# A change to a kernel

A Trainium2 kernel in raw Bass. Each change is traced through the code before it is run; then its result is given, and at the end why.

## The inputs

From the reference program:

~~~python
D_MODEL = 1024
BATCH = 1
SEQ = 256
DEPTH = 2
MEM_TOKENS = 256
GRID_W = 64
A_HEADS = 4
A_HEAD_DIM = D_MODEL // 8
A_WIDTH = A_HEADS * A_HEAD_DIM
A_CONV = 5
A_CHUNK = 128
B_HEADS = 8
B_HEAD_DIM = D_MODEL // 16
B_WIDTH = B_HEADS * B_HEAD_DIM
NA_ROWS = 8
NA_COLS = 16
C_HEADS = 8
C_HEAD_DIM = D_MODEL // 16
C_WIDTH = C_HEADS * 2 * C_HEAD_DIM
Q_BLOCK = 128
X_HEADS = 4
X_HEAD_DIM = D_MODEL // X_HEADS
FFN_HIDDEN = -(-8 * D_MODEL // (3 * 256)) * 256
ROPE_THETA = 10000.0
LN_EPS = 1e-5
DEEPNORM_ALPHA = (2 * DEPTH) ** 0.25
DEEPNORM_BETA = (8 * DEPTH) ** -0.25
N_EVEN = (DEPTH + 1) // 2
N_ODD = DEPTH // 2
EVEN_IN = 4 * A_WIDTH + 4 * A_HEADS + 3 * B_WIDTH
STATE_NEG = -1e30
MEM_LEN = 256
BLOCK_Q = 128
H_A = 8
DH_A = 64
DC_A = 128
H_IDX = 8
DH_IDX = 64
TOPK_MAX = 256
H_SB = 8
DH_SB = 64
C_CONV = 512
CONV_W = 3
W_A = H_A * DH_A
W_SB = H_SB * DH_SB
W_BRANCH = 512
N_BRANCH = 3
H_X = 4
DH_X = 128
D_FF = 2816
N_BUCKETS = 32
MAX_DISTANCE = 128
N_LN = 4
def setup_inputs(seed=0):
    out = dict(first_inputs(seed))
    for name, value in second_inputs(seed + 1).items():
        if name != "x":
            out[name + "_2"] = value
    return out
def setup_inputs(seed=0):
    import zlib
    import numpy as np
    out = dict(_drawn_inputs(seed))
    spreads = {}
    factors = {'even_rpb': 8.0,
     'odd_lambda': 6.864,
     'odd_subln_g': 7.336,
     'b_gate_2': 8.0,
     'kv_norm_g_2': 8.0,
     'rel_bias_2': 8.0}
    for name, (base, spread) in spreads.items():
        noise = np.random.default_rng([zlib.crc32(name.encode()), seed]).standard_normal(out[name].shape)
        drawn = base * np.exp(spread * noise) if base else spread * noise
        out[name] = __import__('jax').numpy.asarray(drawn.astype(out[name].dtype))
    for name, factor in factors.items():
        out[name] = (out[name] * factor).astype(out[name].dtype)
    return out
~~~

## The kernel

This version passes the check below. Parts that the changes do not touch are left out, as marked.

~~~python
from contextlib import ExitStack
import numpy as np
import concourse.bass as bass
from concourse import mybir
F32 = mybir.dt.float32
F32R = mybir.dt.float32r
ALU = mybir.AluOpType
ACT = mybir.ActivationFunctionType
AX = mybir.AxisListType.X
P = 128
D = 1024
KC = D // P
S = 256
TB = S // P
TILE = 2048
RAW, PARTS = 3, 3
# ... lines 17 to 19 left out
EPS = 1e-5
# ... lines 21 to 27 left out
CONST = {}
# ... lines 29 to 34 left out
def shape_constants():
# ... lines 36 to 45 left out
    rot = np.zeros((P, P))
# ... lines 47 to 54 left out
    c["cos"] = np.tile(np.cos(ang), (4, 1))
    c["sin"] = np.tile(np.sin(ang), (4, 1))
# ... lines 57 to 70 left out
def program(nc, ctx, A, out, LAST=14):
    def sb(name, shape, dt=F32, on=None):
        return (on or ctx).enter_context(nc.sbuf_tensor(name, shape, dt))
    def sem(name):
        return ctx.enter_context(nc.semaphore(name))
    x = sb("x", [P, TB, D])
    z = sb("z", [P, TB, D])
    xh = sb("xh", [P, KC, S], F32R)
    xl = sb("xl", [P, KC, S], F32R)
# ... lines 80 to 85 left out
    oh = sb("oh", [P, KC, S], F32R)
    ol = sb("ol", [P, KC, S], F32R)
# ... lines 88 to 91 left out
    ident = sb("ident", [P, P])
    ones = sb("ones", [P, P])
    prob = sb("prob", [P, 2, 512])
    probT = sb("probT", [P, 2, 512])
    logit = sb("logit", [P, 2, 512])
# ... lines 97 to 144 left out
    oc = sb("oc", [P, 640], F32, st)
    rq = sb("rq", [P, 16, S], F32, st)
    rt = sb("rt", [P, 3, 512], F32, st)
    rs = sb("rs", [P, 2, 512], F32, st)
    dv = sb("dv", [P, TB, D], F32, st)
    lamt = sb("lamt", [P, 4, 64], F32, st)
    lam = sb("lam", [P, 8], F32, st)
    on = sb("on", [P, 8, TB, P], F32, st)
    osq = sb("osq", [P, 2, TB * P], F32, st)
    oss = sb("oss", [P, 3, 8 * TB], F32, st)
# ... lines 155 to 184 left out
    ps = [ctx.enter_context(nc.psum_tensor(f"bank{b}", [P, 512], F32)) for b in range(8)]
# ... lines 186 to 190 left out
    def sig(name):
        if name not in named:
            named[name] = sem(name)
        return named[name]
    weight_tiles = []
    where = {}
    uses = [0] * 8
    given = [0] * 8
    turn = {"acc": 0, "work": 0}
    halves = {}
    def result(name):
        b, n, _, _ = where[name]
        return ps[b], b, n
    SUB = []
    for layer in range(2):
        for kind in (("even", "odd")[layer], "cross", "ffn"):
            SUB.append((kind, 1, layer, 0))
    for layer in range(2):
        for kind, which in (("ffn", 0), ("merge", 0), ("cross", 0), ("ffn", 1)):
# ... lines 210 to 215 stand in the diff
        if block_no == 1:
            return A["ffn_w_gu"][layer], A["ffn_w_down"][layer]
        return A["ffn_w_in_2"][layer, which], A["ffn_w_out_2"][layer, which]
    def norm_of(j):
        kind, blk, layer, which = SUB[j]
        if blk == 1:
            return A["ln_g"][layer, j % 3], A["ln_b"][layer, j % 3], 1.0
        n = (j - 6) % 4
        return A["ln_g_2"][layer, n], A["ln_b_2"][layer, n], 0.5 if kind == "ffn" else 1.0
    def cross_of(blk, layer):
        if blk == 1:
            return A["mem"][0], A["mem_wq"][layer], A["mem_wkv"][layer], A["mem_wo"][layer], 2
        return A["mem_2"][0], A["xa_wq_2"][layer], A["xa_wkv_2"][layer], A["xa_wo_2"][layer], 1
    def cross_after(j):
        return j + 1 < LAST and SUB[j + 1][0] == "cross"
    half_names, copies, in_banks, mem_start = [], [], [], {}
    def await_halves(eng, n):
        eng.wait_ge(sig("part_high"), n)
        b, _, _, freed = where[half_names[n - 1]] if in_banks[n - 1] else (None,) * 4
# ... lines 235 to 240 left out
    def _(pe):
        owed = [0]
        counted = [0]
        def mm(o, a, b, start, stop, full=None, transpose=False):
            ins = pe.transpose(o, a, b) if transpose else pe.matmul(o, a, b, start=start, stop=stop)
            if full is not None:
                bank = where[full][0]
                where[full][2] = min(len(weight_tiles) - 1, counted[0])
                ins.then_inc(bank_full[bank], 1)
            elif owed[0]:
                ins.then_inc(sig("weights_used"), owed[0])
                counted[0] += owed[0]
                owed[0] = 0
        def take(name, ring="work", frees=1):
            b = turn[ring] % 4 + (4 if ring == "work" else 0)
            turn[ring] += 1
            if given[b]:
                pe.wait_ge(bank_free[b], given[b])
            given[b] += frees
            uses[b] += 1
            assert name not in where, name
            where[name] = [b, uses[b], 0, given[b]]
            return ps[b]
        def await_read(*names):
            for name in names:
                pe.wait_ge(bank_free[where[name][0]], where[name][3])
        def weights(pieces, nk):
            n = len(weight_tiles)
            w = sum(piece.shape[-1] for piece in pieces)
            weight_tiles.append((pieces, nk, w))
            pe.wait_ge(sig("w_high"), n + 1)
            pe.wait_ge(sig("w_low"), n + 1)
            s = n % PARTS
            return (wh[:, s, 0:nk * w].rearrange("p (k c) -> p k c", k=nk),
                    wl[:, s, 0:nk * w].rearrange("p (k c) -> p k c", k=nk))
        def three(o, ah, al, bh, bl, first, last, full=None):
            mm(o, ah, bl, first, False)
            mm(o, al, bh, False, False)
            mm(o, ah, bh, False, last, full)
        def parts(name, in_bank=True):
            halves[name] = len(halves)
            half_names.append(name)
            copies.append((copies[-1] if copies else 0) + (not in_bank))
            in_banks.append(in_bank)
        def await_parts(n=None):
            await_halves(pe, len(halves) if n is None else n)
        def proj_T(name, pieces, nk, sh, sl, k0=0, ring="work", frees=1, entry=False):
            h, l = weights(pieces, nk)
            o = take(name, ring, frees)
            for m in range(2):
                for k in range(nk):
                    if entry and m == 0 and k % 4 == 0:
                        await_parts(len(halves) - 1 + k // 4)
                    c = slice(m * P, m * P + P)
# ... lines 295 to 307 stand in the diff
                        tok = slice(t * P, t * P + P)
                        last = k0 + k == k_total - 1
                        three(o[t][:, 0:width], sh[:, k0 + k, tok], sl[:, k0 + k, tok], h[:, k, :], l[:, k, :],
                              k0 + k == 0, last, names[t] if last else None)
                owed[0] += 1
        def to_T(name, src, ring="work"):
            o = take(name, ring)
            for c in range(4):
                mm(o[:, c * P:c * P + P], src[:, c * P:c * P + P], ident[:, :], True, True,
                   name if c == 3 else None, transpose=True)
        def x_to_T(i, blocks=range(TB)):
            for t in blocks:
                if i == 0:
                    pe.wait_ge(sig("x_loaded"), 16)
                for half in range(2):
# ... lines 323 to 325 left out
                    parts(("xT", i, t, half))
        def mem_to_T(j):
            mem_no[0] += 1
            pe.wait_ge(sig("mem_loaded"), 16 * mem_no[0])
            for t in range(TB):
                for half in range(2):
                    to_T(("memT", j, t, half), mem_n[:, t, half * 512:half * 512 + 512])
                    parts(("memT", j, t, half))
        def y_tile(j, W, half, k0, kc):
            if k0 == 0:
                for t in range(TB):
                    take(("y", j, t, half), "acc")
            return weights([W[k0 * P:min(k0 + 4, kc) * P, half * 512:half * 512 + 512]], min(4, kc - k0))
        def y_products(j, t, half, k0, kc, sh, sl, tile):
            h, l = tile
            name = ("y", j, t, half)
            o = ps[where[name][0]]
            for k in range(k0, min(k0 + 4, kc)):
                tok = slice(t * P, t * P + P)
                three(o[:, :], sh[:, k, tok], sl[:, k, tok], h[:, k - k0, :], l[:, k - k0, :], k == 0, k == kc - 1,
                      name if k == kc - 1 else None)
        def y_step(j, W, half, k0, kc, sh, sl):
            tile = y_tile(j, W, half, k0, kc)
            for t in range(TB):
                y_products(j, t, half, k0, kc, sh, sl, tile)
            owed[0] += 1
        def out_proj(j, W, kc, sh, sl, need=None, steps=None):
            if steps is None:
                steps = [(half, k0) for half in range(2) for k0 in range(0, kc, 4)]
            held = 0 if cross_after(j) else 3 if kc > KC else 2
            for half, k0 in steps[:len(steps) - held]:
                if need:
                    need(min(k0 + 4, kc))
                y_step(j, W, half, k0, kc, sh, sl)
                if half == 0 and k0 + 4 >= kc and cross_after(j):
                    mem_start[j + 1] = len(halves)
                    mem_to_T(j + 1)
            tiles = []
            for half, k0 in steps[len(steps) - held:]:
                if need:
                    need(min(k0 + 4, kc))
                tiles.append(y_tile(j, W, half, k0, kc))
                y_products(j, 0, half, k0, kc, sh, sl, tiles[-1])
            for i, (half, k0) in enumerate(steps[len(steps) - held:]):
                if i == held - 1 and j + 1 < LAST:
                    x_to_T(j + 1, [0])
                y_products(j, 1, half, k0, kc, sh, sl, tiles[i])
                owed[0] += 1
            if cross_after(j):
                cross_kv(j + 1)
            elif j + 1 < LAST:
                x_to_T(j + 1, [1])
        def gate_tile(l_, k):
            n, i = divmod(k, 3)
            c0 = 4296 + 1024 * i + n * S
            proj_T(("bgate", l_, n, i), [A["w_mix_in_2"][l_][:, c0:c0 + S]], KC, xh, xl)
        def conv_tile(l_, i):
            what, c0 = (("cc", 3272), ("ch", 3784), ("cb", 2760))[i % 3]
# ... lines 384 to 387 left out
        def cross_kv(j):
            _, blk, layer, _ = SUB[j]
            _, _, wkv, _, c = cross_of(blk, layer)
            await_parts()
# ... lines 392 to 397 left out
        def transposed_probs(u, src):
            pe.wait_ge(sig("prob_ready"), unit[0] + u + 1)
            name = ("T", unit[0] + u)
            o = take(name)
            for kb in range(TB):
                for t in range(TB):
                    mm(o[:, kb * S + t * P:kb * S + t * P + P], src(t, kb), ident[:, :], True, True,
                       name if kb == 1 and t == 1 else None, transpose=True)
        def cross(j):
            _, blk, layer, _ = SUB[j]
            _, wq, _, wo, c = cross_of(blk, layer)
            await_parts()
# ... lines 410 to 414 left out
            steps = [(half, k0) for k0 in range(0, 4 * c, 4) for half in range(2)]
            for t in range(4 + 3):
# ... lines 417 to 428 left out
                if c == 2 and t == 5:
                    await_parts(base + 2)
                    y_step(j, wo, *steps[0], 4 * c, oh, ol)
                if t >= 3:
                    u = t - 3
                    await_read(("T", unit[0] + u))
# ... lines 435 to 444 left out
            await_parts()
            out_proj(j, wo, 4 * c, oh, ol, steps=steps[2:] if c == 2 else steps)
        def ffn(j):
# ... lines 448 to 454 left out
            out_proj(j, wdown, HC, hh, hl, need=lambda k: await_parts(base + (k + 1) // 2))
        def even(j):
            W = A["even_w_in"][0]
            await_parts()
# ... lines 459 to 533 left out
            for t in range(TB):
                for d in range(2):
                    await_read(("ST", d, t))
                    o = take(("num", d, t), "acc")
                    for hd in range(4):
                        mm(o[:, hd * P:hd * P + P], smT[:, d, t, hd, :], av[:, t, hd, 0:P], True, True,
                           ("num", d, t) if hd == 3 else None)
            await_read(("bq", 0), ("bq", 1), ("bk", 0), ("bk", 1), ("bv", 0), ("bv", 1))
            def score(u):
                r = slice(64 * (u % 2), 64 * (u % 2) + 64)
                o = take(("S", unit[0] + u))
                for tb in range(TB):
                    mm(o[:, tb * S:tb * S + S], bq[r, u // 2, tb * P:tb * P + P], bk[r, u // 2, :], True, True,
                       ("S", unit[0] + u) if tb == 1 else None)
            for t in range(TB):
                pe.wait_ge(sig("mlstm_out"), t + 1)
                to_T(("hT", t), logit[:, t, :])
                parts(("aT", t), in_bank=False)
            mlstm_parts = len(halves)
            for t in range(8 + 3):
                if 2 <= t < 10:
                    u = t - 2
                    transposed_probs(u, lambda tb, kb: prob[:, u % 2, tb * S + kb * P:tb * S + kb * P + P])
                if t < 8:
                    score(t)
                if t in (1, 3):
                    await_parts(mlstm_parts)
                    y_step(j, A["even_w_out"][0], t // 2, 0, KC, oh, ol)
                if t >= 3:
                    u = t - 3
                    await_read(("T", unit[0] + u))
                    heads_out(("O", unit[0] + u - u % 2), u, lambda kb: bv[:, kb, u * 64:u * 64 + 64],
                              lambda kb: probT[:, u % 2, kb * S:kb * S + S], "work")
            unit[0] += 8
            await_parts()
            out_proj(j, A["even_w_out"][0], KC, oh, ol, steps=[(0, 4), (1, 4)])
        def heads_out(name, u, v_of, p_of, ring="acc"):
            o = take(name, ring) if u % 2 == 0 else ps[where[name][0]]
            r = slice(64 * (u % 2), 64 * (u % 2) + 64)
            for kb in range(TB):
                mm(o[r, 0:S], v_of(kb), p_of(kb), kb == 0, kb == 1, name if u % 2 and kb == 1 else None)
            if u % 2:
# ... lines 576 to 625 stand in the diff
            await_parts()
            proj_N([("ckv", l_, t) for t in range(TB)], W, 512, P, KC, xh, xl)
            h, l = weights([W[:, 1152:1216], W[:, 1152:1216], W[:, 1216:1224]], KC)
            o = take(("ik", l_))
            for k in range(KC):
                three(o[:, 0:S], h[:, k, 0:P], l[:, k, 0:P], xh[:, k, :], xl[:, k, :], k == 0, k == KC - 1,
                      ("ik", l_) if k == KC - 1 else None)
            o = take(("iw", l_))
            for t in range(TB):
                for k in range(KC):
                    tok = slice(t * P, t * P + P)
                    three(o[:, t * 8:t * 8 + 8], xh[:, k, tok], xl[:, k, tok], h[:, k, P:P + 8], l[:, k, P:P + 8],
                          k == 0, k == KC - 1, ("iw", l_) if t == 1 and k == KC - 1 else None)
            owed[0] += 1
            for n in range(2):
                proj_T(("iq", l_, n), [W[:, 640 + n * S:640 + n * S + S]], KC, xh, xl)
            pe.wait_ge(sig("ckv_normed"), 2 * (l_ + 1))
            o = take(("ckT", l_))
            for t in range(TB):
                mm(o[:, t * P:t * P + P], ckn[:, t, :], ident[:, :], True, True, ("ckT", l_) if t == 1 else None,
                   transpose=True)
            await_read(("ik", l_), ("iq", l_, 0), ("iq", l_, 1))
            for u in range(8):
                r = slice(64 * (u % 2), 64 * (u % 2) + 64)
                o = take(("dot", l_, u))
                for tb in range(TB):
                    mm(o[:, tb * S:tb * S + S], iqT[r, u // 2, tb * P:tb * P + P], ikT[r, :], True, True,
                       ("dot", l_, u) if tb == 1 else None)
            for n in range(2):
                proj_T(("qa", l_, n), [W[:, n * S:n * S + S]], KC, xh, xl)
            for n in range(2):
                proj_T(("qs", l_, n), [W[:, 1224 + n * S:1224 + n * S + S]], KC, xh, xl)
            for n in range(2):
                proj_T(("ks", l_, n), [W[:, 1736 + n * S:1736 + n * S + S]], KC, xh, xl)
            proj_N([("vs", l_, t) for t in range(TB)], W, 2248, 512, KC, xh, xl)
# ... lines 661 to 689 left out
            for t in range(-1, 8 + 4):
# ... lines 691 to 704 left out
                if 3 <= t <= 10:
                    u = t - 3
                    await_read(("T", unit[0] + u))
# ... lines 708 to 723 left out
            await_parts()
# ... lines 725 to 730 left out
            await_parts()
            out_proj(j, A["w_mix_out_2"][l_], KC, oh, ol)
        unit = [0]
# ... lines 734 to 746 left out
    def raw_tile(n):
        _, nk, w = weight_tiles[n]
        return raw[:, n % RAW, 0:nk * w]
    @block.scalar
    def _(act):
# ... lines 752 to 754 left out
        unit = [0]
        def split_to(n):
            while tile[0] <= min(n, len(weight_tiles) - 1):
                t = tile[0]
                act.wait_ge(raw_full[t % RAW], raw_done[t])
                if t >= PARTS:
                    act.wait_ge(sig("weights_used"), t - PARTS + 1)
                _, nk, w = weight_tiles[t]
                act.activation(wh[:, t % PARTS, 0:nk * w], raw_tile(t), ACT.Copy).then_inc(sig("w_high"), 1)
                tile[0] += 1
        def ahead(name, look=PARTS - 1):
            split_to(where[name][2] + look)
        def get(name, look=PARTS - 1):
            b, n, _, _ = where[name]
            ahead(name, look)
            act.wait_ge(bank_full[b], n)
            return ps[b]
        def await_read(name):
            act.wait_ge(bank_free[where[name][0]], where[name][3])
        def free(name, ins):
            ins.then_inc(bank_free[where[name][0]], 1)
        def link(ins):
            step[0] += 1
            ins.then_inc(sig("act_step"), 1)
            act.wait_ge(sig("act_step"), step[0])
        def high(name, dst, src):
            assert halves[name] == high_no[0], name
            high_no[0] += 1
            act.activation(dst, src, ACT.Copy).then_inc(sig("part_high"), 1)
        def wait(name, n):
            act.wait_ge(sig(name), n)
        def quad(ap):
            return ap.rearrange("p (c s) -> p c s", c=4)
        def two(ap):
            return ap.rearrange("p (c s) -> p c s", c=2)
# ... lines 790 to 794 left out
        def norm(j):
            for t in range(TB):
                ahead(("y", j, 1 if cross_after(j) else t, 1))
                wait("var_ready", 2 * j + t + 1)
                act.activation(mv[:, t, 2:3], mv[:, t, 1:2], ACT.Sqrt).then_inc(sig("std_ready"), 1)
                if j + 1 < LAST and not cross_after(j):
                    x_to_T(j + 1, [t])
        def out_proj(j):
            if cross_after(j):
                for t in range(TB):
                    for half in range(2):
                        name = ("memT", j + 1, t, half)
                        high(name, mh[:, half * 4:half * 4 + 4, t * P:t * P + P], quad(get(name)[:, :]))
            norm(j)
            if cross_after(j):
                c = cross_of(SUB[j + 1][1], 0)[4]
                for n in range(2 * c):
                    name = ("xk", j + 1, n)
                    o = get(name)
                    free(name, act.activation(xk[:, 2 * n:2 * n + 2, :], two(o[:, :]), ACT.Copy))
                x_to_T(j + 1)
        def exps(g, src, dst, k0=0):
# ... lines 817 to 821 left out
        def probs_T(g):
            name = ("T", g)
            o = get(name)
            free(name, act.activation(probT[:, g % 2, :], o[:, :], ACT.Copy))
        def softmax(n_units, biased, after, beside=None):
# ... lines 827 to 847 left out
        def cross(j):
            c = cross_of(SUB[j][1], 0)[4]
            base = unit[0]
            def query(n):
                name = ("xq", j, n)
                o = get(name)
                free(name, act.activation(xq[:, 2 * n:2 * n + 2, :], two(o[:, :]), ACT.Copy,
                                          scale=float((c * P) ** -0.5)))
# ... lines 856 to 876 left out
        def even(j):
# ... lines 878 to 896 left out
            for n in range(2):
                o = get(("bk", n))
                free(("bk", n), act.activation(bk[:, 2 * n:2 * n + 2, :], two(o[:, :]), ACT.Copy))
            ahead("cum")
# ... lines 901 to 904 left out
            act.activation(mm_[:, 5, :, :, :], mm_[:, 5, :, :, :], ACT.Exp, scale=-1.0).then_inc(sig("mlstm_small"), 1)
# ... lines 906 to 912 left out
            for d in range(2):
                for half in range(2):
                    name = ("KV", d, half)
                    o = get(name)
                    free(name,
                           act.activation(cn[:, d, 2 * half:2 * half + 2, :],
                                          o[:, 0:260].rearrange("p (h e) -> p h e", h=2), ACT.Copy))
            for t in range(TB):
                for d in range(2):
                    name = ("ST", d, t)
                    o = get(name)
                    free(name, act.activation(smT[:, d, t, :, :], quad(o[:, :]), ACT.Copy))
            for t in range(TB):
                await_read(("hT", t))
                wait("distances_stored", 16)
                high(("aT", t), oh[:, 0:4, t * P:t * P + P], quad(probT[:, t, :]))
            base = unit[0]
            def after(u):
                if u % 2:
                    name = ("O", base + u - 1)
                    o = get(name)
                    high(name, oh[:, 4 + u // 2, :], o[:, 0:S])
# ... lines 935 to 960 stand in the diff
            out_proj(j)
        def gate_tile(l_, k):
            n, i = divmod(k, 3)
            name = ("bgate", l_, n, i)
            o = get(name)
            if k >= 10:
                await_read(("branch", l_, (k - 2) // 3, (k - 2) % 3))
            for m in range(2):
                r = ROWS["b_gate_2"] + (l_ * 3 + i) * 8 + 2 * n + m
                ins = act.activation(open_gate(k)[:, m * S:m * S + S], o[:, m * S:m * S + S], ACT.Sigmoid,
                                     bias=pc[:, r:r + 1])
            free(name, ins)
        def conv_tile(l_, i):
            n = i // 3
            if i % 3 == 0:
# ... lines 976 to 978 left out
                free(("cc", l_, n), act.activation(bm[:, 1, :], o[:, :], ACT.Copy))
            elif i % 3 == 2:
                get(("cb", l_, n))
                await_read(("cb", l_, n))
                high(("yc", l_, n), yh[:, 8 + 2 * n:10 + 2 * n, :], two(bm[:, 1, :]))
        def merge(j):
            l_ = SUB[j][2]
            ahead(("ckv", l_, 1))
            wait("ckv_var", l_ + 1)
            act.activation(cks[:, 2:4], cks[:, 0:2], ACT.Sqrt).then_inc(sig("ckv_std"), 1)
            o = get(("ik", l_))
            free(("ik", l_), act.activation(ikT[:, :], o[:, 0:S], ACT.Copy))
            for n in range(2):
                o = get(("iq", l_, n))
                free(("iq", l_, n),
                       act.activation(iqT[:, 2 * n:2 * n + 2, :], two(o[:, :]), ACT.Copy))
# ... lines 995 to 1011 left out
            for t in range(8 + 2):
# ... lines 1013 to 1020 left out
                if 1 <= t <= 8:
                    u = t - 1
                    await_read(("later", l_, u))
                    act.activation(probT[:, u % 2, :], logit[:, u % 2, :], ACT.Exp).then_inc(sig("stick_probs"), 1)
# ... lines 1025 to 1032 left out
            for t in range(-1, 8 + 4):
                if 2 <= t < 10:
                    probs_T(unit[0] + t - 2)
                if 0 <= t < 8:
# ... lines 1037 to 1039 left out
                    exps(g, logit[:, g % 2, :], prob[:, g % 2, :]).then_inc(sig("exp_done"), 1)
# ... lines 1041 to 1064 left out
    def _(dve):
# ... lines 1066 to 1068 left out
        unit = [0]
        biased_no = [0]
        def split_to(n):
            while tile[0] <= min(n, len(weight_tiles) - 1):
                t = tile[0]
                dve.wait_ge(raw_full[t % RAW], raw_done[t])
                dve.wait_ge(sig("w_high"), t + 1)
                if t >= PARTS:
                    dve.wait_ge(sig("weights_used"), t - PARTS + 1)
                _, nk, w = weight_tiles[t]
                dve.tensor_tensor(wl[:, t % PARTS, 0:nk * w], raw_tile(t),
                                  wh[:, t % PARTS, 0:nk * w].bitcast(F32), ALU.subtract)\
                   .then_inc(sig("w_low"), 1)
                tile[0] += 1
        def ahead(name, look=PARTS - 1):
            split_to(where[name][2] + look)
        def get(name, look=PARTS - 1):
            b, n, _, _ = where[name]
            ahead(name, look)
            dve.wait_ge(bank_full[b], n)
            return ps[b]
        def free(name, ins):
            ins.then_inc(bank_free[where[name][0]], 1)
        def await_read(name):
            dve.wait_ge(bank_free[where[name][0]], where[name][3])
        def wait(name, n):
            dve.wait_ge(sig(name), n)
        def link(ins):
            step[0] += 1
            ins.then_inc(sig("dve_step"), 1)
            dve.wait_ge(sig("dve_step"), step[0])
        def low(name, dst, src, hi, from_bank=True):
            assert halves[name] == low_no[0], name
            low_no[0] += 1
            wait("part_high", low_no[0])
            assert in_banks[low_no[0] - 1] == from_bank, name
            ins = dve.tensor_tensor(dst, src, hi.bitcast(F32), ALU.subtract)
            if from_bank:
                free(name, ins)
            else:
                ins.then_inc(sig("part_low"), 1)
        def copy_used(name):
            wait("part_low", copies[halves[name]])
        def quad(ap):
            return ap.rearrange("p (c s) -> p c s", c=4)
        def two(ap):
            return ap.rearrange("p (c s) -> p c s", c=2)
        def along(v, n):
            return v.unsqueeze(2).broadcast_to([P, v.shape[1], n])
# ... lines 1118 to 1124 left out
        def out_proj(j):
# ... lines 1126 to 1144 left out
            for t in range(TB):
# ... lines 1146 to 1155 left out
                for half in range(2):
# ... lines 1157 to 1162 left out
                    dve.scalar_tensor_tensor(x[:, t, f], z[:, t, f], mv[:, t, 3:4], gb[:, 1, f],
                                             ALU.mult, ALU.add).then_inc(sig("x_ready"), 1)
# ... lines 1165 to 1190 left out
                free(("S", g), dve.tensor_tensor(logit[:, g % 2, :], o[:, :], bm[:, g % 2, :], ALU.add))
# ... lines 1192 to 1229 left out
        def even(j):
# ... lines 1231 to 1314 left out
            for d in range(2):
                t2 = 1 - d
                for half in range(2):
# ... lines 1318 to 1320 left out
                    free(name, dve.tensor_tensor(cn[:, d, h2, :], o[:, 0:260].rearrange("p (h e) -> p h e", h=2),
                                                 along(mm_[:, 6, d, t2, h2], 130), ALU.mult))
                    await_read(name)
                link(dve.tensor_tensor(mm_[:, 8, d, t2, :], mm_[:, 8, d, t2, :], cn[:, d, :, P], ALU.add))
# ... lines 1325 to 1327 left out
            link(dve.reciprocal(mm_[:, 9, :, :, :], mm_[:, 9, :, :, :]))
            for t in range(TB):
                for d in range(2):
                    name = ("num", d, t)
                    o = get(name)
                    h_d = quad(prob[:, d, :])
                    rd = along(mm_[:, 9, d, t, :], P)
# ... lines 1335 to 1337 left out
                    else:
                        free(name, dve.tensor_tensor(h_d, quad(o[:, :]), cn[:, d, :, 0:P], ALU.add))
                        await_read(name)
                        link(dve.tensor_tensor(h_d, h_d, rd, ALU.mult))
                dve.tensor_tensor(logit[:, t, :], prob[:, 0, :], prob[:, 1, :], ALU.add)\
                   .then_inc(sig("mlstm_out"), 1)
                wait("mlstm_out", t + 1)
            dve.wait_ge(bank_free[where[("ao", 1)][0]], where[("ao", 1)][3])
            for t in range(TB):
                name = ("hT", t)
                o = get(name)
                free(name, dve.tensor_tensor(quad(probT[:, t, :]), quad(o[:, :]), ao[:, :, t * P:t * P + P], ALU.mult))
            for t in range(TB):
                low(("aT", t), ol[:, 0:4, t * P:t * P + P], quad(probT[:, t, :]), oh[:, 0:4, t * P:t * P + P], False)
            base = unit[0]
            def after(u):
                if u % 2:
                    name = ("O", base + u - 1)
                    o = get(name)
                    low(name, ol[:, 4 + u // 2, :], o[:, 0:S], oh[:, 4 + u // 2, :])
# ... lines 1358 to 1365 stand in the diff
            dve.tensor_reduce(lam[:, 0:2], rt[:, 0, 0:128].rearrange("p (a e) -> p a e", a=2), AX, ALU.add)\
               .then_inc(sig("lam_sums"), 1)
            wait("lam_exp", 1)
            link(dve.tensor_tensor(lam[:, 4:5], lam[:, 3:4], lam[:, 2:3], ALU.subtract))
            link(dve.tensor_scalar(lam[:, 5:6], lam[:, 4:5], -LAM_INIT, None, ALU.add))
            link(dve.tensor_scalar(lam[:, 6:7], pc[:, ROWS["odd_subln_g"]:ROWS["odd_subln_g"] + 1],
# ... lines 1372 to 1397 stand in the diff
                        o = get(("S", g, c))
                        ins = dve.tensor_reduce(nmax[:, g % 2, 2 * c:2 * c + 2], two(o[:, :]), AX, ALU.max,
                                                negate=True)
                    ins.then_inc(sig("neg_max"), 1)
                if 1 <= t <= 8:
                    g = unit[0] + t - 1
                    buf = (prob, logit)[(t - 1) % 2]
                    await_read(("S", g, 0))
                    await_read(("S", g, 1))
                    link(dve.reciprocal(rden[:, g % 2, :], psum_e[:, g % 2, :]))
                    link(dve.tensor_scalar(rden[:, g % 2, 2:4], rden[:, g % 2, 2:4], lam[:, 5:6], None, ALU.mult))
                    for tb in range(TB):
                        sl = slice(tb * S, tb * S + S)
                        ins = dve.tensor_scalar(buf[:, 0, sl], buf[:, 0, sl], rden[:, g % 2, tb:tb + 1], None, ALU.mult)
                    link(ins)
                    for tb in range(TB):
                        sl = slice(tb * S, tb * S + S)
# ... lines 1415 to 1442 stand in the diff
            n = i // 3
            y = two(bm[:, 1, :])
            if i % 3 == 0:
                ahead(("cc", l_, n))
            elif i % 3 == 1:
                name = ("ch", l_, n)
                o = get(name)
                wait("zc_pads", l_ + 1)
                await_read(("cc", l_, n))
                free(name, dve.tensor_tensor(zc[:, :, 2:2 + S], y, two(o[:, :]), ALU.mult))
                await_read(name)
                for tap in range(3):
                    for k in range(2):
# ... lines 1456 to 1459 left out
                        else:
                            ins = dve.scalar_tensor_tensor(y[:, k, :], zc[:, k, tap:tap + S], w, y[:, k, :],
                                                           ALU.mult, ALU.add)
                    link(ins)
            else:
# ... lines 1465 to 1467 left out
                k = slice(8 + 2 * n, 10 + 2 * n)
                low(("yc", l_, n), yl[:, k, :], y, yh[:, k, :], False)
        def merge(j):
# ... lines 1471 to 1477 left out
            link(dve.tensor_reduce(cks[:, 0:2], cksq[:, :, :], AX, ALU.add))
            dve.tensor_scalar(cks[:, 0:2], cks[:, 0:2], 1.0 / P, EPS, ALU.mult, ALU.add).then_inc(sig("ckv_var"), 1)
# ... lines 1480 to 1593 left out
    def _(pool):
        step = [0]
        unit = [0]
        biased = [0]
        mems = [0]
        def await_read(name):
            pool.wait_ge(bank_free[where[name][0]], where[name][3])
        def link(ins):
            step[0] += 1
            ins.then_inc(sig("pool_step"), 1)
            pool.wait_ge(sig("pool_step"), step[0])
        def const(dst, name, width, what):
            c0 = CONST[name][0]
            pool.dma_start(dst, A["consts"][:, c0:c0 + width]).then_inc(sig(what), 16)
# ... lines 1608 to 1623 left out
        def even(j):
            def load(u):
                for r in range(4):
# ... lines 1627 to 1629 left out
                    c0 = (r // 2) * S
                    pool.dma_start(bm[q, u % 2, c0:c0 + S].rearrange("p (a c) -> p a c", a=4), src)\
                        .then_inc(sig(f"bias_loaded{u % 2}"), 16)
            def mask(u):
# ... lines 1634 to 1636 left out
                pool.tensor_tensor(b, b, m, ALU.add).then_inc(sig("bias_ready"), 1)
# ... lines 1638 to 1669 left out
        def merge(j):
# ... lines 1671 to 1675 left out
            pool.dma_start(uv[:, :, :], A["w_uv_2"][l_].rearrange("h c d -> c h d")).then_inc(sig("latent_weights"), 16)
# ... lines 1677 to 1690 left out
            for u in range(8):
# ... lines 1692 to 1694 left out
                for tb in range(TB):
                    c0 = P * (1 - tb)
# ... lines 1697 to 1711 left out
        pool.dma_start(gbias[:, :], A["even_gate_b"][0].partition_broadcast(P)).then_inc(sig("even_loaded"), 16)
        pool.dma_start(brel0[:, :], A["rel_bias_2"]).then_inc(sig("rel_loaded"), 16)
# ... lines 1714 to 1720 left out
    def _(sp):
        c0 = CONST["ident"][0]
        sp.dma_start(ident[:, :], A["consts"][:, c0:c0 + P]).then_inc(sig("ident_loaded"), 16)
        sp.dma_start(x[:, :, :], A["x"][0].rearrange("(t p) d -> p t d", p=P)).then_inc(sig("x_loaded"), 16)
        for t, (pieces, nk, w) in enumerate(weight_tiles):
# ... lines 1726 to 1729 left out
            c0 = 0
            for piece in pieces:
# ... lines 1732 to 1734 left out
                c0 = c1
# ... lines 1736 to 1752 left out
~~~

## The check

Each version is built for the chip and then run in the instruction-level simulator with its race detector on. The run must end, and the outputs must be finite and agree with the reference within bounds. A version can fail by a data race, a semaphore race, a deadlock, NaN or inf, wrong values, a read of memory that it has not written, or a refusal by the build. The simulator fills memory that was never written with NaN and refuses most reads of bytes that still belong to an earlier tile.

## Change 1, to the kernel above

~~~diff
--- before.py
+++ after.py
@@ -210,6 +210,7 @@
             SUB.append((kind, 2, layer, which))
     STICK_GATES = {6: 0, 7: 1, 8: 2, 9: 3}
     LATENT_GATES = {0: 4, 1: 5, 9: 6, 10: 7}
+    ROPE_ORDER = (0, 4, 1, 5, 2, 6, 3, 7)
     def open_gate(k):
         return gs[:, k // 2 + 4 * (k % 2), :] if k < 8 else prob[:, k % 2, :]
     def ffn_weights(block_no, layer, which):
@@ -295,13 +296,14 @@
                     three(o[:, m * S:m * S + S], h[:, k, c], l[:, k, c], sh[:, k0 + k, :], sl[:, k0 + k, :],
                           k == 0, k == nk - 1, name if m == 1 and k == nk - 1 else None)
             owed[0] += 1
-        def proj_N(names, W, c0, width, k_total, sh, sl, ring="work", frees=1, need=None):
-            o = [take(name, ring, frees) for name in names]
+        def proj_N(names, W, c0, width, k_total, sh, sl, steps=None, ring="work"):
             per = min(TILE // width, k_total)
-            for k0 in range(0, k_total, per):
+            for k0 in steps or range(0, k_total, per):
                 nk = min(per, k_total - k0)
-                if need:
-                    need(k0 + nk)
+                if k0 == 0:
+                    for name in names:
+                        take(name, ring)
+                o = [ps[where[name][0]] for name in names]
                 h, l = weights([W[k0 * P:(k0 + nk) * P, c0:c0 + width]], nk)
                 for t in range(TB):
                     for k in range(nk):
@@ -576,50 +578,70 @@
                 parts(name)
         def odd(j):
             W = A["odd_w_in"][0]
-            for n in range(8 + 1):
-                if n < 8:
-                    proj_T(("rp", n), [W[:, n * S:n * S + S]], KC, xh, xl, entry=n == 0)
-                if n >= 1:
-                    await_read(("rp", n - 1))
-                    if n == 1:
-                        pe.wait_ge(sig("odd_loaded"), 16)
-                    o = take(("rot", n - 1), "acc")
-                    mm(o[:, :], oc[:, 0:P], rs[:, (n - 1) % 2, :], True, True, ("rot", n - 1))
-            for half in range(2):
-                proj_N([("dv", t, half) for t in range(TB)], W, 2048 + half * 512, 512, KC, xh, xl)
-            await_read(*[("dv", t, half) for t in range(TB) for half in range(2)])
-            pe.wait_ge(sig("rope_done"), 8)
-            for t in range(8 + 2):
+            wo = A["odd_w_out"][0]
+            def rope_tile(i):
+                n = ROPE_ORDER[i]
+                proj_T(("rp", i), [W[:, n * S:n * S + S]], KC, xh, xl, entry=i == 0)
+            def rotate(i):
+                await_read(("rp", i))
+                if i == 0:
+                    pe.wait_ge(sig("odd_loaded"), 16)
+                o = take(("rot", i), "acc")
+                mm(o[:, :], oc[:, 0:P], rs[:, i % 2, :], True, True, ("rot", i))
+            def values(half, steps=None):
+                proj_N([("dv", t, half) for t in range(TB)], W, 2048 + half * 512, 512, KC, xh, xl, steps,
+                       ("work", "acc")[half])
+            def normed_to_T(units):
+                for u in units:
+                    pe.wait_ge(sig("diff_normed"), u + 1)
+                    o = take(("OT", u))
+                    for tb in range(TB):
+                        mm(o[:, tb * P:tb * P + P], on[:, u, tb, :], ident[:, :], True, True,
+                           ("OT", u) if tb == 1 else None, transpose=True)
+                    parts(("OT", u), in_bank=False)
+            rope_tile(0)
+            rope_tile(1)
+            rotate(0)
+            rope_tile(2)
+            rotate(1)
+            values(0)
+            rotate(2)
+            for t in range(8 + 3):
+                if 2 <= t < 10:
+                    u = t - 2
+                    buf = (prob, logit)[u % 2]
+                    transposed_probs(u, lambda tb, kb: buf[:, 0, tb * S + kb * P:tb * S + kb * P + P])
                 if t < 8:
+                    pe.wait_ge(sig("rope_done"), 2 * (t // 2) + 2)
                     for c in range(2):
                         r = slice(64 * c, 64 * c + 64)
                         o = take(("S", unit[0] + t, c))
                         for tb in range(TB):
                             mm(o[:, tb * S:tb * S + S], rq[r, t, tb * P:tb * P + P], rq[r, 8 + t, :], True, True,
                                ("S", unit[0] + t, c) if tb == 1 else None)
-                if 1 <= t <= 8:
-                    u = t - 1
-                    buf = (prob, logit)[u % 2]
-                    transposed_probs(u, lambda tb, kb: buf[:, 0, tb * S + kb * P:tb * S + kb * P + P])
-                if t >= 2:
-                    u = t - 2
-                    await_read(("T", unit[0] + u))
+                if t + 3 < 8:
+                    rope_tile(t + 3)
+                elif t + 3 < 10:
+                    values(1, [4 * (t - 5)])
+                if t >= 3:
+                    u = t - 3
+                    await_read(("T", unit[0] + u), ("dv", 0, u // 4), ("dv", 1, u // 4))
                     o = take(("O", unit[0] + u), "acc")
                     for tb in range(TB):
                         for kb in range(TB):
                             mm(o[:, tb * P:tb * P + P], probT[:, u % 2, kb * S + tb * P:kb * S + tb * P + P],
                                dv[:, kb, u * P:u * P + P], kb == 0, kb == 1,
                                ("O", unit[0] + u) if tb == 1 and kb == 1 else None)
-            for u in range(8):
-                pe.wait_ge(sig("diff_normed"), u + 1)
-                o = take(("OT", u))
-                for tb in range(TB):
-                    mm(o[:, tb * P:tb * P + P], on[:, u, tb, :], ident[:, :], True, True,
-                       ("OT", u) if tb == 1 else None, transpose=True)
-                parts(("OT", u), in_bank=False)
+                if t + 3 < 8:
+                    rotate(t + 3)
+            normed_to_T(range(4))
+            await_parts()
+            y_step(j, wo, 0, 0, KC, oh, ol)
+            normed_to_T(range(4, 8))
+            y_step(j, wo, 1, 0, KC, oh, ol)
             unit[0] += 8
             await_parts()
-            out_proj(j, A["odd_w_out"][0], KC, oh, ol)
+            out_proj(j, wo, KC, oh, ol, steps=[(0, 4), (1, 4)])
         def merge(j):
             _, _, l_, _ = SUB[j]
             W = A["w_mix_in_2"][l_]
@@ -935,26 +957,39 @@
             softmax(8, True, after)
             out_proj(j)
         def odd(j):
+            ahead(("rp", 0))
             wait("lam_sums", 1)
             act.activation(lam[:, 2:4], lam[:, 0:2], ACT.Exp).then_inc(sig("lam_exp"), 1)
-            for n in range(8):
-                o = get(("rp", n))
-                if n >= 2:
-                    wait("rope_done", n - 1)
-                free(("rp", n), act.activation(rs[:, n % 2, :], o[:, :], ACT.Copy,
-                                                            scale=0.125 if n < 4 else 1.0))
-            for t in range(8 + 1):
+            def rope_tile(i):
+                o = get(("rp", i))
+                if i >= 2:
+                    wait("rope_done", i - 1)
+                free(("rp", i), act.activation(rs[:, i % 2, :], o[:, :], ACT.Copy,
+                                               scale=0.125 if ROPE_ORDER[i] < 4 else 1.0))
+            def deviations(half):
+                wait("diff_var", half + 1)
+                v = slice(8 * half, 8 * half + 8)
+                act.activation(oss[:, 1, v], oss[:, 0, v], ACT.Sqrt).then_inc(sig("diff_std"), 1)
+            for i in range(3):
+                rope_tile(i)
+            for t in range(8 + 2):
+                if t >= 2:
+                    probs_T(unit[0] + t - 2)
                 if t < 8:
                     g = unit[0] + t
                     for c in range(2):
                         src = get(("S", g, c))
                         wait("neg_max", g + 1)
                         free(("S", g, c), exps(g, src, (prob, logit)[t % 2][:, c, :], k0=2 * c))
-                if t >= 1:
-                    probs_T(unit[0] + t - 1)
-            wait("diff_var", 1)
-            act.activation(oss[:, 1, :], oss[:, 0, :], ACT.Sqrt).then_inc(sig("diff_std"), 1)
+                if t + 3 < 8:
+                    rope_tile(t + 3)
+                if t == 7:
+                    ahead(("O", unit[0] + 4))
+                    deviations(0)
+            ahead(("O", unit[0] + 7))
+            deviations(1)
             for u in range(8):
+                ahead(("OT", u))
                 await_read(("OT", u))
                 high(("OT", u), oh[:, u, :], osq[:, u % 2, :])
             unit[0] += 8
@@ -1358,8 +1393,8 @@
             softmax(8, True, after)
             out_proj(j)
         def odd(j):
+            ahead(("rp", 0))
             wait("lam_loaded", 16)
-            wait("odd_loaded", 16)
             lt = lamt[:, :, :].rearrange("p (a b) e -> p a b e", b=2)
             link(dve.tensor_tensor(rt[:, 0, 0:128].rearrange("p (a e) -> p a e", a=2), lt[:, :, 0, :], lt[:, :, 1, :],
                                    ALU.mult))
@@ -1372,26 +1407,48 @@
                                    1.0 - LAM_INIT, None, ALU.mult))
             cos = oc[:, 128:384].unsqueeze(1).broadcast_to([P, 2, S])
             sin = oc[:, 384:640].unsqueeze(1).broadcast_to([P, 2, S])
-            for n in range(8 + 1):
-                if n < 8:
-                    split_to(where[("rp", n)][2] + PARTS - 1)
-                if n >= 1:
-                    k = n - 1
-                    name = ("rot", k)
-                    o = get(name)
-                    if k:
-                        wait("rope_done", k)
-                    free(name, dve.tensor_tensor(two(rt[:, 0, :]), two(o[:, :]), sin, ALU.mult))
-                    link(dve.tensor_tensor(two(rt[:, 1, :]), two(rs[:, k % 2, :]), cos, ALU.mult))
-                    await_read(name)
-                    dve.tensor_tensor(rq[:, 2 * k:2 * k + 2, :], two(rt[:, 0, :]), two(rt[:, 1, :]), ALU.add)\
-                       .then_inc(sig("rope_done"), 1)
-            for half in range(2):
+            def rope(k):
+                name = ("rot", k)
+                ahead(("rp", k))
+                o = get(name)
+                n = ROPE_ORDER[k]
+                if k == 0:
+                    wait("odd_loaded", 16)
+                else:
+                    wait("rope_done", k)
+                free(name, dve.tensor_tensor(two(rt[:, 0, :]), two(o[:, :]), sin, ALU.mult))
+                link(dve.tensor_tensor(two(rt[:, 1, :]), two(rs[:, k % 2, :]), cos, ALU.mult))
+                await_read(name)
+                dve.tensor_tensor(rq[:, 2 * n:2 * n + 2, :], two(rt[:, 0, :]), two(rt[:, 1, :]), ALU.add)\
+                   .then_inc(sig("rope_done"), 1)
+            def values(half):
                 for t in range(TB):
                     name = ("dv", t, half)
                     o = get(name)
                     free(name, dve.tensor_copy(dv[:, t, half * 512:half * 512 + 512], o[:, :]))
-            for t in range(8 + 2):
+            def variances(half):
+                v = slice(8 * half, 8 * half + 8)
+                dve.tensor_scalar(oss[:, 0, v], oss[:, 2, v], 1.0 / P, EPS, ALU.mult, ALU.add)\
+                   .then_inc(sig("diff_var"), 1)
+            def norm_heads(half):
+                wait("diff_std", half + 1)
+                v = slice(8 * half, 8 * half + 8)
+                link(dve.reciprocal(oss[:, 2, v], oss[:, 1, v]))
+                for u in range(4 * half, 4 * half + 4):
+                    dve.tensor_tensor(on[:, u, :, :], on[:, u, :, :], along(oss[:, 2, 2 * u:2 * u + 2], P), ALU.mult)\
+                       .then_inc(sig("diff_normed"), 1)
+            def normed(u):
+                name = ("OT", u)
+                o = get(name)
+                if u >= 2:
+                    copy_used(("OT", u - 2))
+                free(name, dve.tensor_scalar(osq[:, u % 2, :], o[:, 0:S], lam[:, 6:7], None, ALU.mult))
+                low(name, ol[:, u, :], osq[:, u % 2, :], oh[:, u, :], False)
+            rope(0)
+            rope(1)
+            values(0)
+            rope(2)
+            for t in range(8 + 3):
                 if t < 8:
                     g = unit[0] + t
                     for c in range(2):
@@ -1415,28 +1472,28 @@
                         ins = dve.scalar_tensor_tensor(buf[:, 0, sl], buf[:, 1, sl], rden[:, g % 2, 2 + tb:3 + tb],
                                                        buf[:, 0, sl], ALU.mult, ALU.add)
                     ins.then_inc(sig("prob_ready"), 1)
-                if t >= 2:
-                    u = t - 2
+                if t == 6:
+                    values(1)
+                if t >= 3:
+                    u = t - 3
                     name = ("O", unit[0] + u)
                     o = get(name)
                     free(name, dve.tensor_copy(on[:, u, :, :], two(o[:, 0:2 * P])))
                     await_read(name)
                     link(dve.tensor_tensor(two(osq[:, u % 2, :]), on[:, u, :, :], on[:, u, :, :], ALU.mult))
                     link(dve.tensor_reduce(oss[:, 2, 2 * u:2 * u + 2], two(osq[:, u % 2, :]), AX, ALU.add))
-            dve.tensor_scalar(oss[:, 0, :], oss[:, 2, :], 1.0 / P, EPS, ALU.mult, ALU.add)\
-               .then_inc(sig("diff_var"), 1)
-            wait("diff_std", 1)
-            link(dve.reciprocal(oss[:, 2, :], oss[:, 1, :]))
-            for u in range(8):
-                dve.tensor_tensor(on[:, u, :, :], on[:, u, :, :], along(oss[:, 2, 2 * u:2 * u + 2], P), ALU.mult)\
-                   .then_inc(sig("diff_normed"), 1)
-            for u in range(8):
-                name = ("OT", u)
-                o = get(name)
-                if u >= 2:
-                    copy_used(("OT", u - 2))
-                free(name, dve.tensor_scalar(osq[:, u % 2, :], o[:, 0:S], lam[:, 6:7], None, ALU.mult))
-                low(name, ol[:, u, :], osq[:, u % 2, :], oh[:, u, :], False)
+                if t + 3 < 8:
+                    rope(t + 3)
+                if t == 6:
+                    variances(0)
+                if t == 7:
+                    norm_heads(0)
+            variances(1)
+            for u in range(4):
+                normed(u)
+            norm_heads(1)
+            for u in range(4, 8):
+                normed(u)
             unit[0] += 8
             out_proj(j)
         def conv_tile(l_, i):
~~~

### Trace

1. Hunks in order.
 - `ROPE_ORDER` is a new constant permutation.
 - `proj_N` drops `need`/`frees`, gains `steps`, and takes its banks when `k0 == 0`.
 - PE `odd` is pipelined: rope tiles in pairs, values half 0 early and half 1 in the acc ring, scores, transposes and products offset by one more trip, output projection split in two.
 - ACT `odd`: `rope_tile`, `deviations(half)` on `oss`, added `ahead` calls.
 - DVE `odd`: early `ahead`, the `odd_loaded` wait moved, then `rope`, `values`, `variances`, `norm_heads`, `normed` interleaved.

2. `proj_N`. With `steps=None` and width 512, `per` is 4 and k0 runs 0, 4. `values(1, [4 * (t - 5)])` gives `[0]` at t=5 and `[4]` at t=6; `[0]` is a non-empty list, so `steps or` keeps it. The second call finds the banks through `where`, and `start` is true only at `k0 + k == 0`, `last` only at 7. The printed callers pass no removed keyword. Callers in left-out lines of `even` cannot be checked.

3. Rope order. Tiles i=0,1 are n=0,4, filling `rq[0:2]` and `rq[8:10]`, which are query and key for t=0,1. PE waits `2 * (t // 2) + 2`: 2 for t=0,1, 4 for t=2,3, 8 for t=6,7. Eight increments exist. The scale test uses `ROPE_ORDER[i] < 4`, the query tiles. The values match the old order.

4. `rs` has two slots. ACT writes tile i after `rope_done` reaches i-1, so rope i-2 has finished, and with it its rotation matmul and its read of `rs`. This slot reuse is ordered. `rt` reuse waits `rope_done` k.

5. Acc banks, counted from 0: rot0..3 in 0..3, rot4 0, rot5 1, O0 2, rot6 3, O1 0, rot7 1, dv half 1 in 2 and 3, O2 0, O3 1, O4 2, O5 3, O6 0, O7 1. Does the open accumulation in 2 and 3 meet another group between t=5 and t=6? Only O2 is taken there, in bank 0. O4 needs bank 2 freed, which DVE does in `values(1)` at t=6, before its O4 at t=7. No collision.

6. Work banks: rp0 4, rp1 5, rp2 6, dv half 0 in 7 and 4, S0 5 and 6, rp3 7, S1 4 and 5, rp4 6, T0 7. The middle repeats: S 4 and 5, rp 6, T 7. The end is T4 6, S6 7 and 4, T5 5, S7 6 and 7, T6 4, T7 5, OT0..3 6, 7, 4, 5. S7 needs T4 read: ACT does `probs_T(4)` at its t=6 before S6. Each take is met by an earlier read.

7. Weight tiles, with the first called B: rp0..2 are B..B+2, dv half 0 B+3, B+4, rp3..7 B+5..B+9, dv half 1 B+10, B+11, the four output steps B+12..B+15. Could ACT or DVE block before splitting a tile PE needs?
 - `get` splits up to the recorded count plus 2 before waiting. rp0 gives B+2, rp1 and rot0 B+3, rp2 and rot1 B+4, so half 0 has its tiles before rot2.
 - DVE's `values(0)` asks for B+6, needing `w_high` from ACT. ACT reaches it in `get(("S", g, 0))` at t=0, once rope 0 is done. B+7 needs the first S0 matmul, which waits `rope_done` 2, given before `values(0)`.
 - At O0 DVE asks for B+10, while ACT splits B+10 at tile 6 in its t=3. Before that ACT needs neg_max 4 and `rope_done` 4, both given earlier. So no cycle.
 - O1, O2, O3 ask for B+11, B+12, B+13; ACT splits them at tile 7, T4, T5. OT4 records B+12, the last tile made by then, hence B+14, used by the third output step.

8. Cross-engine order at a middle trip, t=4. PE: T2 needs prob_ready 3 (DVE t=3); S4 needs `rope_done` 6 (DVE t=2); rp7; O1 needs T1 read; rot7 needs rp7 read. ACT: T2, S4 after neg_max 5, tile 7 after `rope_done` 6. DVE: S4, probabilities 3, O1, rope 7. DVE's O-then-rope order equals PE's order. At the first trip rot3 follows tile 3, which waits `rope_done` 2. The trips close.

9. Shared buffers. ACT overwrites `prob` or `logit` for t after `probs_T(t - 2)`, so that transpose has read it and DVE has finished with `psum_e`. `probT` slot g%2 is rewritten after T_g; PE issues O_{g-2} at trip g+1 and T_g at g+2. The TensorE page of the Trainium skill states that matmuls start and complete in program order, so the earlier reads are done. `dv` is awaited by half `u // 4`, matching columns `u * P`.

10. Normalisation halves. After O3 at t=6 units 0..3 have filled `oss[:, 2, 0:8]`, linked; `variances(0)` reads exactly these. ACT's `deviations(0)` at t=7 follows T5 and S7, both fed by DVE before its `norm_heads(0)` waits. Half 1 writes columns 8..15 only, after O7. `reciprocal` over slot 2 is linked before use, and `diff_normed` counts u+1 in order.

11. Tail. PE transposes units 0..3, awaits parts, runs the (0,0) step on `oh`/`ol` chunks 0..3, transposes 4..7 and runs (1,0). DVE does `normed(0..3)` before `norm_heads(1)`, the order in which PE needs them, so the waits between the two engines close no cycle. ACT writes `oh[:, 4:8]` while PE reads 0..3: disjoint. `osq` is rewritten after `copy_used`, which follows ACT's copy. Both y pairs stay open in four acc banks; `out_proj` with the remaining steps continues them, and the next sublayer's memory transposes use the work ring.

12. The moved `odd_loaded` wait: do `lam` operations read anything it covers? They read `lamt` (behind `lam_loaded`) and `pc`, whose load lies in left-out lines. `oc` is read only in `rope`, after the wait at k=0, and on PE behind its own wait. The early `ahead` on ACT and DVE splits at most B+2, which needs `weights_used` B, given by a transpose of x at the end of the previous `out_proj`.

13. Forecast. The riskiest new access is half 1 of the values, accumulating in acc banks across two trips; step 5's bank sequence and the `("dv", ...)` await close it. No printed line leaves a cycle or unordered access. The remaining doubt is left-out `proj_N` callers and the `pc` load. A pass is expected.

Verdict before the run: it passes the check (chance of passing: 83 in 100).

### Result

The version passed the check.

## Why change 1 passed

A near version deadlocked:

~~~text
DeadlockException: Deadlock detected!
simulate(): machine quiescent with 18 timeline(s) still parked — deadlock:
  Core 0: ACT waits for DVE, DVE waits for PE, PE waits for ACT.
  Core 0: ACT is stuck at I-18276 (Activation, kernel.py:839): neg_max (Sem158) is 18 and must be >= 19. DVE I-21295 (TensorReduce, kernel.py:1455) would add 1, but DVE is stuck at it; 29 more instructions would add to it.
  Core 0: DVE is stuck at I-21295 (TensorReduce, kernel.py:1455): bank_full7 (Sem107) is 36 and must be >= 38. PE I-3991 (Matmult, kernel.py:246) would add 1, but comes 1 instruction after I-3990, where PE is stuck; 103 more instructions would add to it.
[cut]
~~~

From that version to this one:

~~~diff
--- before.py
+++ after.py
@@ -297,5 +297,5 @@
                           k == 0, k == nk - 1, name if m == 1 and k == nk - 1 else None)
             owed[0] += 1
-        def proj_N(names, W, c0, width, k_total, sh, sl, steps=None):
+        def proj_N(names, W, c0, width, k_total, sh, sl, steps=None, ring="work"):
             per = min(TILE // width, k_total)
             for k0 in steps or range(0, k_total, per):
@@ -303,5 +303,5 @@
                 if k0 == 0:
                     for name in names:
-                        take(name)
+                        take(name, ring)
                 o = [ps[where[name][0]] for name in names]
                 h, l = weights([W[k0 * P:(k0 + nk) * P, c0:c0 + width]], nk)
@@ -590,5 +590,6 @@
                 mm(o[:, :], oc[:, 0:P], rs[:, i % 2, :], True, True, ("rot", i))
             def values(half, steps=None):
-                proj_N([("dv", t, half) for t in range(TB)], W, 2048 + half * 512, 512, KC, xh, xl, steps)
+                proj_N([("dv", t, half) for t in range(TB)], W, 2048 + half * 512, 512, KC, xh, xl, steps,
+                       ("work", "acc")[half])
             def normed_to_T(units):
                 for u in units:
~~~

The fragile place is the second half of the values, whose accumulation stays open from `values(1, [0])` at t=5 to `[4]` at t=6. `("work", "acc")[half]` puts it in the acc ring.

Count acc takes from rot0 as slot 0: half 1 gets slots 2 and 3, O2 slot 0, O3 slot 1. Slot 2 is needed again by O4 at t=7, after DVE's `values(1)` at t=6.

In the near version `take(name)` used the work ring. With rp0 in relative slot 0, T3 and S5 take 3, 0, 1; half 1 takes 2 and 3; T4 takes 0, and S6 takes 1 and 2. The second S6 bank is the open one. PE must issue S6 before `[4]`, and DVE must reduce both S6 banks before `values(1)`, so neither can free it.

The message fits. Eight units of `even` and four of `cross` precede, so neg_max 19 is t=6. `bank_full7` lacks two increments, likely one for the half-1 bank and one for S6. ACT waits for neg_max; PE's wait on ACT is not explained by the printed part of the message and is likely an ACT count on that bank. The rule comes from the code: a bank is retaken only after the releases it is owed.

On a chip. No chip run of this version is shown, and a pass in the simulator leaves that open.

The trace in hindsight. The forecast was right. Step 5 decided it, by running the acc ring through the open accumulation and finding its release in `values(1)` at t=6; step 6 gives the matching work sequence without half 1. The bank numbers in steps 5 and 6 assume each ring starts at its first bank; the message's `bank_full7` suggests the work labels are likely one higher, which leaves the reuse order unchanged. The weight counts of step 7 recount: O0 asks for B+10, O3 for B+13, OT4 for B+14. Step 2 left unseen `proj_N` callers open and step 12 the `pc` load; the pass settles both for the simulator.

To carry over. When an accumulation is split across trips of a pipelined loop, count the takes of its bank ring between its first and last product. Check that no take in between lands on its banks.
